# A change to a kernel

A Trainium2 kernel in raw Bass. Each change is traced through the code before it is run; then its result is given, and at the end why.

## The inputs

From the reference program:

~~~python
D_MODEL = 1024
BATCH = 1
SEQ = 256
DEPTH = 2
CHUNK = 64
N_MIXERS = 2
DA_HEADS = 8
DA_HEAD_DIM = 64
DA_V_DIM = 2 * DA_HEAD_DIM
DA_PROJ = 3 * DA_HEADS * 2 * DA_HEAD_DIM
Q_BLOCK = 128
GLA_HEADS = 4
GLA_KEY_WIDTH = D_MODEL // 2
GLA_VAL_WIDTH = D_MODEL
GLA_DK = GLA_KEY_WIDTH // GLA_HEADS
GLA_DV = GLA_VAL_WIDTH // GLA_HEADS
GLA_PROJ = 2 * GLA_KEY_WIDTH + 2 * GLA_VAL_WIDTH
GLA_GATE_RANK = 16
GLA_TAU = 16.0
FFN_DIM = 2816
N_EXPERTS = 8
TOP_K = 2
EXPERT_DIM = 3584
EXPERT_BLOCK = 256
NORM_EPS = 1e-6
kernel_name = "hybrid_diffattn_gla_moe_adaln_encoder"
_drawn_inputs = setup_inputs
def setup_inputs(seed: int = 0) -> dict:
    key = jax.random.key(seed)
    ks = iter(jax.random.split(key, 40))
    n_a = (DEPTH + 1) // 2
    n_b = DEPTH // 2
    D = D_MODEL
    def nrm(shape, scale):
        return jax.random.normal(next(ks), shape, jnp.float32) * scale
    def gain(shape):
        return 1.0 + nrm(shape, 0.05)
    return {
        "x": nrm((BATCH, SEQ, D), 1.0),
        "c": nrm((BATCH, D), 1.0),
        "ada_w": nrm((DEPTH, D, 6 * D), D ** -0.5),
        "ada_b": nrm((DEPTH, 6 * D), 0.02),
        "norm1_g": gain((DEPTH, D)),
        "norm2_g": gain((DEPTH, D)),
        "da_w_in": nrm((n_a, D, DA_PROJ), D ** -0.5),
        "da_q_gain": gain((n_a, 2, DA_HEAD_DIM)),
        "da_k_gain": gain((n_a, 2, DA_HEAD_DIM)),
        "da_lam_q1": nrm((n_a, DA_HEAD_DIM), 0.1),
        "da_lam_k1": nrm((n_a, DA_HEAD_DIM), 0.1),
        "da_lam_q2": nrm((n_a, DA_HEAD_DIM), 0.1),
        "da_lam_k2": nrm((n_a, DA_HEAD_DIM), 0.1),
        "da_subln_g": gain((n_a, DA_V_DIM)),
        "da_w_out": nrm((n_a, DA_HEADS * DA_V_DIM, D), (DA_HEADS * DA_V_DIM) ** -0.5),
        "gla_w_in": nrm((n_b, D, GLA_PROJ), D ** -0.5),
        "gla_w_a1": nrm((n_b, D, GLA_GATE_RANK), D ** -0.5),
        "gla_w_a2": nrm((n_b, GLA_GATE_RANK, GLA_KEY_WIDTH), GLA_GATE_RANK ** -0.5),
        "gla_b_a": nrm((n_b, GLA_KEY_WIDTH), 0.1),
        "gla_out_g": gain((n_b, GLA_DV)),
        "gla_w_out": nrm((n_b, GLA_VAL_WIDTH, D), GLA_VAL_WIDTH ** -0.5),
        "ffn_w1": nrm((n_a, D, FFN_DIM), D ** -0.5),
        "ffn_w3": nrm((n_a, D, FFN_DIM), D ** -0.5),
        "ffn_w2": nrm((n_a, FFN_DIM, D), FFN_DIM ** -0.5),
        "moe_router": nrm((n_b, D, N_EXPERTS), D ** -0.5),
        "moe_w1": nrm((n_b, N_EXPERTS, D, EXPERT_DIM), D ** -0.5),
        "moe_w3": nrm((n_b, N_EXPERTS, D, EXPERT_DIM), D ** -0.5),
        "moe_w2": nrm((n_b, N_EXPERTS, EXPERT_DIM, D), EXPERT_DIM ** -0.5),
    }
def setup_inputs(seed=0):
    import zlib
    import numpy as np
    out = dict(_drawn_inputs(seed))
    spreads = {}
    factors = {'da_k_gain': 3.006, 'da_lam_q1': 6.995, 'da_lam_k1': 8.0}
    for name, (base, spread) in spreads.items():
        noise = np.random.default_rng([zlib.crc32(name.encode()), seed]).standard_normal(out[name].shape)
        drawn = base * np.exp(spread * noise) if base else spread * noise
        out[name] = __import__('jax').numpy.asarray(drawn.astype(out[name].dtype))
    for name, factor in factors.items():
        out[name] = (out[name] * factor).astype(out[name].dtype)
    return out
~~~

## The kernel

This version passes the check below. Parts that the changes do not touch are left out, as marked.

~~~python
import math
from contextlib import ExitStack
import concourse.bass as bass
from concourse import mybir
ALU = mybir.AluOpType
ACT = mybir.ActivationFunctionType
AX_X = mybir.AxisListType.X
F32 = mybir.dt.float32
F32R = mybir.dt.float32r
I32 = mybir.dt.int32
P = 128
D = 1024
S = 256
TT = S // P
KT = D // P
# ... lines 16 to 29 left out
FW = 512
FPC = FW // P
ECW = [1024, 1024, 1024, 512]
# ... lines 33 to 36 left out
SLOTS = 6
SLOT = KT * FW
SUB = 1024
PPC = SLOT // SUB
PIECES = 5
OVER = 4
AHEAD = PIECES - 1
BASE = "ABABCBAB"
KINDS = BASE + "A" * OVER
PLACES = (NE - 1, 3, 1, 4, 0, 5, 2, 6)
HALF = 64
XT = 32
CAPS = {"A": P, "B": HALF, "C": P + XT}
SPREAD_BANKS = {"A": (2, 3, 4, 5), "B": (1, 3, 5, 7), "C": (2, 3, 5, 2)}
def stream_before_experts():
    ada = iter([("ada0", i) for i in range(4, 12)] + [("ada1", i) for i in range(12)])
    order = [("ada0", 2), ("ada0", 0), ("in0", 0), ("in0", 2), ("ada0", 3), ("ada0", 1)]
# ... lines 54 to 68 left out
def stream_of_expert(kind):
    order = []
# ... lines 71 to 78 left out
def build(nc, t):
    order = stream_before_experts()
    index = {key: i for i, key in enumerate(order)}
    PRE = len(order)
    orders = {kind: stream_of_expert(kind) for kind in CAPS}
    PER = len(orders["A"])
# ... lines 85 to 103 left out
    PT_AT = {"A": g_last["w3", 0] + 5, "C": g_last["w3", 1] + 4}
    XPT_AT = PT_AT["C"] + 4
    GAIN_AT = g_last["w3", 1] + 5
# ... lines 107 to 109 left out
    GATHER_AT = g_last["w3", ECH - 1] + 5
    LOW_AT = GATHER_AT + 3
    MORE_IN = 3
    LEFTS = {"A": 0, "B": 2 * PER, "C": 2 * PER // 3}
    GROUPS = [(0,), (1, 2), (3, 4), (5, 6), (7,)] + [(NE + o,) for o in range(OVER)]
    group_in = {group[0] - 1: g for g, group in enumerate(GROUPS) if 0 < group[0] < NE}
    SPLITS = [m for m in range(NE + OVER) if KINDS[m] != "B"]
# ... lines 117 to 124 stand in the diff
    ada_order = [k for k in order if k[0].startswith("ada") and k not in by_columns]
    ada_rank = {k: i + 1 for i, k in enumerate(ada_order)}
    ROOT = {"norm0": 0, "qk": 1, "sub": 9, "norm1": 13, "norm2": 14, "gla": 15, "norm3": 19}
    with ExitStack() as ctx:
        def sb(name, shape, dt=F32):
            return ctx.enter_context(nc.sbuf_tensor(name, shape, dt))
        def sem(name):
            return ctx.enter_context(nc.semaphore(name))
        with ExitStack() as of_mixers:
            def sb_mixer(name, shape):
                return of_mixers.enter_context(nc.sbuf_tensor(name, shape, F32))
            V = sb_mixer("V", [P, TT, D])
# ... lines 137 to 139 left out
            hT = sb_mixer("hT", [P, KT, S])
            halves = sb_mixer("halves", [P, P])
            dist = sb_mixer("dist", [P, S])
# ... lines 143 to 150 stand in the diff
        ident = sb("ident", [P, P])
        ones = sb("ones", [P, P])
        slot_no = sb("slot_no", [P, P])
        NPAR = 8 + 16 + 16 + 96 + 5
        C0, N1, N2, AB, QG = 0, 8, 24, 40, 136
        c_act = sb("c_act", [P, KT])
        lam = sb("lam", [P, 4])
        fold = sb("fold", [P, NE])
        mod = sb("mod", [P, 2, 48])
        ada_acc = sb("ada_acc", [P, 2, 1024])
        cols = sb("cols", [P, 4, KT])
        eps = sb("eps", [P, 4])
        gq = sb("gq", [P, 8])
        rstd = sb("rstd", [P, KT, S])
        with ExitStack() as of_work:
            work = of_work.enter_context(nc.sbuf_tensor("work", [P, 2, 2048], F32))
# ... lines 167 to 187 left out
        h_hi = sb("h_hi", [P, TT, D], F32R)
        Pm = sb("Pm", [P, TT, 2 * P], F32R)
# ... lines 190 to 194 left out
        psum = [ctx.enter_context(nc.psum_tensor(f"bank{i}", [P, 512], F32)) for i in range(8)]
        s_small = sem("s_small")
        s_xin = sem("s_xin")
        s_lamin = sem("s_lamin")
        s_late = sem("s_late")
        s_blank = sem("s_blank")
# ... lines 201 to 206 stand in the diff
        s_constv = sem("s_constv")
        s_tp = sem("s_tp")
        s_par = sem("s_par")
# ... lines 210 to 270 left out
        g_hi = sem("g_hi")
        g_lo = sem("g_lo")
        g_free = sem("g_free")
# ... lines 274 to 325 left out
        s_xt2 = sem("s_xt2")
        s_xa = sem("s_xa")
# ... lines 328 to 334 stand in the diff
        s_sct_end = sem("s_sct_end")
        s_add_end = sem("s_add_end")
# ... lines 337 to 378 left out
        before, lower_e = work[:, 1, 0:P], work[:, 1, P:P + NE * NE].rearrange("p (e o) -> p e o", e=NE)
# ... lines 380 to 382 left out
        hidx = work[:, 1, 512:1024].rearrange("p (b j n) -> p b j n", b=2, j=4)
        xb = work[:, 1, 1024:1536].rearrange("p (k n) -> p k n", k=KT)
# ... lines 385 to 390 stand in the diff
        o_lo = w_hi[:, 1:3, :].rearrange("p b (k s) -> p (b k) s", s=S)
        cmp_a = ada_acc[:, 0, 0:128].rearrange("p (t e o) -> p t e o", t=TT, e=NE)
# ... lines 393 to 425 left out
        def slot_view(i, k, n):
            return ring[:, i % SLOTS, 0:k * n].rearrange("p (k n) -> p k n", k=k)
        def expert_source(e, kind, i):
            what, c, part = orders[kind][i]
            own = slice(e, e + 1) if isinstance(e, int) else bass.ds(e, 1)
            if what == "w2":
                w = t["moe_w2"].rearrange("e (s k p) n -> s e p k n", p=P, k=FPC)
                return w[2 * c + part, own, :, :, :].rearrange("o p k n -> p (o k) n"), FPC, D
            n, c0 = ECW[c], 1024 * c
            if n == 1024:
                w = t["moe_" + what].rearrange("e (h k p) n -> e h p k n", p=P, k=FPC)
                return w[own, part, :, :, c0:c0 + n].rearrange("o p k n -> p (o k) n"), FPC, n
            w = t["moe_" + what].rearrange("e (k p) n -> e p k n", p=P)
            return w[own, :, :, c0:c0 + n].rearrange("o p k n -> p (o k) n"), KT, n
# ... lines 440 to 465 left out
        def p_tiles(h):
            hi, lo = ((w_hi[:, 2, :], w_hi[:, 3, :]), (w_hi[:, 4, :], w_lo[:, 0, :]),
                      (w_lo[:, 3, :], w_lo[:, 4, :]), (hg_1[0][:, 0, :], hg_1[0][:, 1, :]))[h % 4]
            return [w.rearrange("p (k n) -> p k n", k=4) for w in (hi, lo)]
        def pieces_of_fill(f):
            c, g = divmod(f - 16, 2)
            return 4 * c + (4 if c in BY_TOKENS else 2 * g + 2)
        def wait_filled(eng, f):
            if f < 16:
                eng.wait_ge(s_fill, f + 1)
            else:
                eng.wait_ge(g_free, pieces_of_fill(f))
        def o_place(k):
# ... lines 479 to 489 stand in the diff
            group = GROUPS[group_of(m)]
            first = 0 if m == group[0] else CAPS[KINDS[group[0]]]
            return slice(first, first + (HALF if KINDS[m] == "B" else P))
        def further_columns_of(m):
            first = columns_of(m).stop
            return slice(first, first + XT)
        def columns_in(g):
            return sum(CAPS[KINDS[m]] for m in GROUPS[g])
        def is_wide(g):
            return 0 < g < len(GROUPS) - OVER
        def gathered_bank(g, n):
# ... lines 501 to 507 stand in the diff
            return m if m < NE - 1 else m - 1
        def left_no(m, i, h):
            before = sum(LEFTS[KINDS[j]] for j in range(m))
            if KINDS[m] == "B":
                return before + 2 * i + h + 1
            return before + sum(what != "w3" for what, c, part in orders["C"][0:i + 1])
        def slots_done(m, i):
            return left_no(m, i, 1)
        def own_width(c):
# ... lines 517 to 537 stand in the diff
            sp.dma_start(x_rows, t["x"][0].rearrange("(t p) d -> p t d", p=P)).then_inc(s_xin, 16)
            def wait_used(key):
                kind, f = key
                if key in by_columns:
                    sp.wait_ge(s_row, by_columns.index(key) + 1)
                elif kind.startswith("ada"):
                    sp.wait_ge(ada_used, ada_rank[key])
                elif kind in ("w1", "w3", "w2"):
                    sp.wait_ge(lo_done, fpiece[kind, f, ffn_width(f) // P - 1] + 1)
                elif key in gkeys:
                    sp.wait_ge(g_lo, 4 * gkeys.index(key) + 4)
                else:
                    sp.wait_ge(s_fill, 2 * proj_rank[key])
            def load(i, key):
                if i >= SLOTS:
                    wait_used(order[i - SLOTS])
                src, k, n = source(key)
                sp.dma_start(slot_view(i, k, n), src).then_inc(landed[i % SLOTS], 16)
            def load_half(key, half):
                i = index[key]
                src, k, n = source(key)
                own = slice(4 * half, 4 * half + 4)
                signal = landed[i] if half else s_early[in_halves.index(key)]
                sp.dma_start(slot_view(i, k, n)[:, own, :], src[:, own, :]).then_inc(signal, 16)
            for i, key in enumerate(order):
                if key in in_halves:
                    load_half(key, 0)
                else:
                    load(i, key)
                if key == by_columns[3]:
                    for late in in_halves:
                        load_half(late, 1)
                if key == ("w1", 1):
                    sp.wait_ge(s_o, H)
                    sp.dma_start(ba_row[:, :], t["gla_b_a"][0:1, :].to_broadcast([P, 512])).then_inc(s_late, 16)
                    sp.dma_start(wa1[:, :, :], t["gla_w_a1"][0].rearrange("(k p) n -> p k n", p=P)).then_inc(s_late, 16)
                    sp.dma_start(wa2[:, :], t["gla_w_a2"][0]).then_inc(s_late, 16)
            sp.wait_ge(s_blank, 1)
            sp.dma_start(router[:, :, 0:NE], t["moe_router"][0].rearrange("(k p) n -> p k n", p=P)).then_inc(s_router, 16)
# ... lines 577 to 590 stand in the diff
                        ids.append(sp.value_load(ovi[0:1, j:j + 1], min_val=0, max_val=NE - 1))
        @block.gpsimd
        def _(pool):
# ... lines 594 to 633 left out
        def _(pe):
# ... lines 635 to 685 left out
            def half_project(key, ready, token_major, g, parts=(0, 1), inner=range(4)):
# ... lines 687 to 689 left out
                src, signal, base = ready
# ... lines 691 to 724 left out
            def by_halves(c, g, half, parts=(0, 1)):
                key = in_halves[c]
# ... lines 727 to 913 left out
            def ffn_out(f):
                n = ffn_width(f) // P
                for j in range(n):
                    q = fpiece["w2", f, j]
                    pe.wait_ge(s_hidl, f * FPC + j + 1)
# ... lines 919 to 921 left out
                    xhi, xlo = hid_hi[:, buf, j // 2, o:o + S], hid_lo[:, buf, j // 2, o:o + S]
# ... lines 923 to 949 left out
            def by_pieces(c, js=range(4), ks=range(KT)):
                x_hi, x_lo = (hg_hi, hg_lo) if c < 6 else (o_hi, o_lo)
                for j in js:
# ... lines 953 to 965 left out
                    else:
# ... lines 967 to 970 left out
                        for k in ks:
                            if q == 24:
                                pe.wait_ge(s_gn, k + 1)
                            at = k if c < 6 else o_place(k)
# ... lines 975 to 979 left out
                    if ks[-1] == KT - 1:
                        last.then_inc(g_free, 1)
            pe.wait_ge(g_lo, 2)
            for k in range(KT):
                pe.wait_ge(s_h, 16 + k + 1)
                for j in range(2):
# ... lines 986 to 990 left out
                    if k == KT - 1:
                        last.then_inc(g_free, 1)
# ... lines 993 to 1175 left out
            def slots_turned(m):
                if m < NE:
                    pe.wait_ge(s_gs, min(m, 1) + 1)
                if KINDS[m] != "B":
                    for tt in range(TT):
                        nc.tensor.transpose(psum[7][:, tt * P:(tt + 1) * P], Pm[:, tt, columns_of(m)].bitcast(F32), ident[:])
                copies_turned(psum[7], m, columns_of(m), HALF if KINDS[m] == "B" else P).then_inc(s_gg, 1)
            def copies_turned(out, m, own, width):
                for row in range(0, P, width):
                    rows = slice(row, row + width)
                    if width < P:
# ... lines 1187 to 1190 left out
                                  stop=(tt == TT - 1))
                return last
            def further_slots_turned(m):
# ... lines 1194 to 1202 stand in the diff
                    else:
                        pe.wait_ge(s_hdh, ECH * m)
                        pe.wait_ge(s_gl, group_of(m) + 1)
                n, width = (FPC, ECW[c]) if parts_of(c) == 2 else (KT, ECW[c])
                hw = own_width(c)
# ... lines 1208 to 1226 stand in the diff
                pe.wait_ge(s_xr, c + 1)
                bank = psum[6 if c else 5]
                for j in range(own_width(c) // P):
                    last = nc.tensor.transpose(bank[:, j * P:(j + 1) * P], xraw[:, j * P:(j + 1) * P], ident[:])
                last.then_inc(s_xtr, 1)
            def expert(m):
                kind = KINDS[m]
                hosts = 0 < m < NE
                for q in range(EQ):
                    i, p = divmod(q, PPC)
                    what, c, part = orders[kind][i]
# ... lines 1238 to 1262 left out
                    for j in range(SUB // 512):
                        if what == "w2":
                            f = 4 * part + p
                            xs = slice(f * P, (f + 1) * P)
                            xhi, xlo = hid_1[0][:, c % 2, xs], hid_1[1][:, c % 2, xs]
                            out = psum[2 + j]
                            first, end = c == 0 and f == 0, c == ECH - 1 and f == FPC - 1
# ... lines 1270 to 1276 stand in the diff
                            if m:
                                pe.wait_ge(s_gl, group_of(m) + 1)
                            else:
                                pe.wait_ge(s_gl_half, 1)
                        if m == 0 and q == PPC and j == 0:
                            pe.wait_ge(s_gl, 1)
                        cs = slice(j * 512, (j + 1) * 512)
                        mm(out[:, :], xhi, whi[:, cs], start=first, stop=False)
                        mm(out[:, :], xhi, wlo[:, cs], start=False, stop=False)
                        last = mm(out[:, :], xlo, whi[:, cs], start=False, stop=end)
                    last.then_inc(w_free, 1)
                    if kind == "C" and p == PPC - 1 and what == "w1":
# ... lines 1289 to 1317 left out
                    if q == GATHER_AT and m in group_in:
                        if kind == "C":
                            pe.wait_ge(s_hdl, ECH * (m + 1))
                            pe.wait_ge(s_xh, ECH)
                        gather(group_in[m], False)
                    if q == LOW_AT and m in group_in:
# ... lines 1324 to 1330 stand in the diff
                            pe.wait_ge(s_gl, group_of(m) + 1)
                        elif what == "w1":
                            pe.wait_ge(s_esl, ECH * m + c)
                        elif what == "w3":
                            pe.wait_ge(s_ea, ECH * m + c)
                        else:
                            if c == 0:
# ... lines 1338 to 1364 stand in the diff
                        spread(m - 1, "B")
                    if i in LIGHT_TURN:
# ... lines 1367 to 1411 left out
        def _(act):
# ... lines 1413 to 1418 left out
            def rows(dst, r0, src, n):
                act.dma_start(dst[r0:r0 + n, :], src).then_inc(s_small, 16)
# ... lines 1421 to 1441 left out
            def split_up_to(q_end):
                while tiles_done[0] <= min(q_end, FQ - 1):
                    q = tiles_done[0]
                    kind, f, j = fpieces[q]
                    wait_landed(act, index[kind, f])
# ... lines 1447 to 1449 left out
                    A(split_tile(w_hi, q), raw_tile(q), ACT.Copy).then_inc(hi_done, 1)
                    tiles_done[0] += 1
            def shift(n, tiles=range(KT)):
# ... lines 1453 to 1458 left out
                for k in tiles:
                    act.wait_ge(s_hp, 8 * n + k + 1)
                    if n in (1, 2):
                        A(hg_hi[:, k, :], sq[:, k, :], ACT.Identity, bias=mod[:, l, c + k:c + k + 1]).then_inc(s_nr, 1)
# ... lines 1463 to 1467 left out
            def root(dst, src, kind):
                A(dst, src, ACT.Sqrt, bias=eps[:, kind:kind + 1]).then_inc(s_root, 1)
# ... lines 1470 to 1476 left out
            for b in range(4):
                act.wait_ge(s_xt, b + 1)
                A(xT[:, 2 * b:2 * b + 2, :], psum[b][:, :], ACT.Copy).then_inc(s_x, 2)
# ... lines 1480 to 1482 left out
            def take_row(r):
                act.wait_ge(s_row, r + 1)
                A(ada_acc[:, r % 2, (r // 2) * FW:(r // 2 + 1) * FW], psum[ROW_BANKS[r]][:, :],
                  ACT.Copy).then_inc(s_rowe, 1)
# ... lines 1487 to 1522 left out
            def take_map(h):
                act.wait_ge(s_pt, h + 1)
                A(maps[:, h, :], psum[4][:, 0:3 * P], ACT.Copy).then_inc(s_pte, 1)
            def head_out(h):
# ... lines 1527 to 1530 left out
                A(oT[:, h, :], psum[o_bank(h)][:, 0:S], ACT.Copy).then_inc(s_oe, 1)
# ... lines 1532 to 1540 left out
            def p_split():
                h = p_done[0]
                wait_landed(act, index["out0", h % 4 // 2])
# ... lines 1544 to 1551 left out
                A(p_tiles(h)[0], p_raw(h), ACT.Copy).then_inc(p_hi, 1)
                p_done[0] += 1
            def round_heads(g):
                act.wait_ge(s_hn, g + 1)
                A(heads_hi[:, 2 * g:2 * g + 2, :], oT[:, 2 * g:2 * g + 2, :], ACT.Copy).then_inc(s_hr, 1)
# ... lines 1557 to 1616 left out
            for q, (what, f, j) in enumerate(fpieces):
                split_up_to(q + AHEAD)
                if what == "w3":
# ... lines 1620 to 1626 left out
                    A(hid_hi[:, f % 2, j // 2, o:o + S], prod_f[:, g % 4, :], ACT.Copy).then_inc(s_hidh, 1)
            g_done = [0]
            def g_split(q_end):
                while g_done[0] <= min(q_end, GQ - 1):
                    q = g_done[0]
                    if q % 4 == 0:
                        wait_landed(act, index[gkeys[q // 4]])
                    if q == 0:
                        act.wait_ge(w_free, PIECES + fpiece["w2", NCH - 2, FPC - 1] + 1)
                    elif q < GSLOTS:
                        act.wait_ge(w_free, PIECES + FQ)
                    else:
                        act.wait_ge(g_free, q - GSLOTS + 1)
                    if q == 17:
                        act.wait_ge(s_qd, 3)
                    A(g_tiles(q)[0], g_raw(q), ACT.Copy).then_inc(g_hi, 1)
# ... lines 1643 to 1657 left out
            A(a1T, psum[4][0:GLA_RANK, 0:S], ACT.Copy).then_inc(s_a1e, 1)
# ... lines 1659 to 1683 left out
            A(kdt[:, 4:8, :], psum[5][:, :], ACT.Copy).then_inc(s_kde, 1)
# ... lines 1685 to 1690 left out
            def take_head(g):
                act.wait_ge(s_go, g + 1)
                A(rstd[:, 2 * g:2 * g + 2, :], psum[6 + g % 2][:, :], ACT.Square)
                A(oT[:, 2 * g:2 * g + 2, :], psum[6 + g % 2][:, :], ACT.Copy).then_inc(s_goe, 1)
# ... lines 1695 to 1697 left out
            def round_head(g):
                act.wait_ge(s_of, g + 1)
                at = o_place(2 * g)
                A(o_hi[:, at:at + 2, :], oT[:, 2 * g:2 * g + 2, :], ACT.Copy).then_inc(s_oh, 1)
# ... lines 1702 to 1728 left out
            g_split(28)
            def split_to(Q_end, m_end):
                while tiles_done[0] <= min(Q_end, piece_no(m_end, EQ - 1)):
# ... lines 1732 to 1738 stand in the diff
            act.wait_ge(s_gn, 8)
            squares(3, range(0, 2))
            split_to(piece_no(0, 0), 0)
# ... lines 1742 to 1749 left out
            for n in range(4):
                act.wait_ge(s_xt2, n + 1)
                tt, half = divmod(n, 2)
                A(x_acc[:, tt, half * 512:(half + 1) * 512], psum[X_BANKS[n]][:, :], ACT.Copy).then_inc(s_xa, 1)
            shift(3)
            act.wait_ge(s_lgr, 1)
            A(logits, psum[6][:, 0:S], ACT.Copy).then_inc(s_lge, 1)
            for n in range(4):
                act.wait_ge(s_ht, n + 1)
                tt, half = divmod(n, 2)
                A(h_hi[:, tt, half * 512:(half + 1) * 512], psum[H_BANKS[n]][:, :], ACT.Copy).then_inc(s_hth, 1)
            act.wait_ge(s_lgm, 1)
            A(rt[:, 4, :], rt[:, 4, :], ACT.Exp).then_inc(s_rexp, 1)
            link(A(small[:, 1, 15:16], ones[:, 0:1], ACT.Silu))
            def gathered(g):
# ... lines 1765 to 1774 stand in the diff
                last.then_inc(s_gh, 1)
            def take_spread(m, host, n):
# ... lines 1777 to 1780 left out
                A(scattered[:, n % 2, :], psum[SPREAD_BANKS[host][n]][:, :], ACT.Copy).then_inc(s_scb, 1)
            def high_out(m):
                act.wait_ge(s_yt, out_no(m) + 1)
                act.wait_ge(s_gge, m + 1)
                if KINDS[m] == "B":
                    last = A(hid_1[0][:, 0, 0:512], y_raw[:, 0:512], ACT.Copy, scale=gcol[:, 0:1])
                else:
                    for half in range(2):
                        own = slice(half * 512, (half + 1) * 512)
                        last = A(hid_1[0][:, 0, own], y_raw[:, own], ACT.Copy, scale=gcol[:, 0:1])
                if KINDS[m] == "C":
                    act.wait_ge(s_ggxe, 1)
                    last = A(hid_1[0][:, 1, 0:512], y_rawx, ACT.Copy, scale=gcol[:, 1:2])
                last.then_inc(s_yh, 1)
            def take_slots(m):
                act.wait_ge(s_gg, m + 1)
# ... lines 1797 to 1807 stand in the diff
                m_end = m + 1 if m + 1 < NE and KINDS[m + 1] != "B" else m
                split_to(piece_no(m, AHEAD - 1), m_end)
                for q in range(EQ):
                    i, p = divmod(q, PPC)
# ... lines 1812 to 1816 left out
                    if q in SILU_AT[kind]:
# ... lines 1818 to 1824 left out
                        if kind == "C":
                            act.wait_ge(slot_left, slots_done(m, last_slot["C"]["w1", c]))
                            if c:
                                act.wait_ge(s_xtr, c)
                            A(xraw[:, 0:own_width(c)], psum[4][:, 0:own_width(c)], ACT.Copy).then_inc(s_xr, 1)
                    if q - 1 in TURN_AT:
# ... lines 1831 to 1836 left out
                        if kind == "C":
# ... lines 1838 to 1840 left out
                            A(hidx[:, turn % 2, 0:js, :], turned[:, :, 0:2 * XT], ACT.Silu).then_inc(s_xs, 1)
                    if q == PT_AT[kind] + 1:
                        take_slots(m)
                    if q == XPT_AT + 1 and kind == "C":
                        act.wait_ge(s_ggx, 1)
                        A(PmTX[:, :], psum[7][:, 0:S], ACT.Copy)
                        A(gcol[:, 1:2], psum[7][:, S:S + 1], ACT.Copy).then_inc(s_ggxe, 1)
# ... lines 1848 to 1856 left out
            def light(m):
# ... lines 1858 to 1860 left out
                for c in range(ECH):
                    act.wait_ge(slot_left, slots_done(m, last_slot["B"]["w1", c]))
# ... lines 1863 to 1865 left out
                    A(hidb[:, c % 2, 0:own_width(c)], psum[4][:, 0:own_width(c)], ACT.Copy).then_inc(s_hdh, 1)
                    if c == 0:
                        take_slots(m)
            def high_end():
                act.wait_ge(s_gge, NE)
                for half in range(2):
                    rows = slice(half * HALF, (half + 1) * HALF)
                    act.wait_ge(s_yt_end, half + 1)
                    A(hid_1[0][rows, 0, 0:512], y_raw[rows, 0:512], ACT.Copy, scale=gcol[rows, 0:1]).then_inc(s_yh_end, 1)
# ... lines 1875 to 1911 left out
        def _(dve):
# ... lines 1913 to 1938 left out
            def ada_steps(count):
                for _ in range(count):
                    chunk, k = divmod(ada_done[0], KT)
                    key = ada_order[chunk]
# ... lines 1943 to 1945 left out
                    if k == 0:
                        wait_landed(dve, index[key])
# ... lines 1948 to 1979 left out
            def normalise(n, tiles=range(KT)):
                r = sq[:, 0, :] if n == 3 else rstd[:, 0, :]
                if n == 3:
                    dve.wait_ge(g_free, GQ)
# ... lines 1984 to 2061 left out
            def low_heads(g):
                dve.wait_ge(s_hr, g + 1)
                pair = slice(2 * g, 2 * g + 2)
# ... lines 2065 to 2152 left out
            def low_hidden(k):
                dve.wait_ge(s_nr, k + 1)
                v.scalar_tensor_tensor(hg_lo[:, k, :], sq[:, k, :], mod[:, 0, 24 + k:25 + k],
                                       hg_hi[:, k, :].bitcast(F32), ALU.add, ALU.subtract).then_inc(s_h, 1)
# ... lines 2157 to 2194 left out
            def low_h(k):
                dve.wait_ge(s_nr, 8 + k + 1)
                v.scalar_tensor_tensor(hg_lo[:, k, :], sq[:, k, :], mod[:, 1, k:k + 1],
                                       hg_hi[:, k, :].bitcast(F32), ALU.add, ALU.subtract).then_inc(s_h, 1)
# ... lines 2199 to 2276 left out
            def low_head(g):
                dve.wait_ge(s_oh, g + 1)
                at = o_place(2 * g)
                v.tensor_tensor(o_lo[:, at:at + 2, :], oT[:, 2 * g:2 * g + 2, :],
                                o_hi[:, at:at + 2, :].bitcast(F32), ALU.subtract).then_inc(s_gn, 2)
# ... lines 2282 to 2429 left out
            def split_to(Q_end, m_end):
                while tiles_done[0] <= min(Q_end, piece_no(m_end, EQ - 1)):
                    Q = tiles_done[0]
                    r, q = divmod(Q - FQ, EQ)
                    dve.wait_ge(hi_done, Q + 1)
                    v.tensor_tensor(w_lo[:, moe_slot(Q), :], raw_piece(SPLITS[r], q), w_hi[:, moe_slot(Q), :].bitcast(F32),
                                    ALU.subtract).then_inc(lo_done, 1)
                    tiles_done[0] += 1
            def gathered(g):
# ... lines 2439 to 2441 left out
                    dve.wait_ge(s_gt, 2 * g + 2)
                for n in range(4 if is_wide(g) else 2):
# ... lines 2444 to 2450 stand in the diff
                    for m in GROUPS[g]:
                        if KINDS[m] == "B":
# ... lines 2453 to 2459 stand in the diff
                last.then_inc(s_gl, 1)
            def scaled_half(dst, bank, half):
                rows = slice(half * HALF, (half + 1) * HALF)
                return v.tensor_tensor(dst[rows, :], psum[bank][rows, :], g2bc[rows, half * 512:(half + 1) * 512], ALU.mult)
            def raw_out(m):
                if KINDS[m] != "A":
                    dve.wait_ge(slot_left, slots_done(m, PER - 1))
                if KINDS[m] != "B":
                    dve.wait_ge(w_free, PIECES + piece_no(m, EQ - 1) + 1)
                for half in range(2):
                    own = slice(half * 512, (half + 1) * 512)
                    if KINDS[m] == "B":
# ... lines 2472 to 2488 left out
            def out_end():
# ... lines 2490 to 2501 left out
                dve.wait_ge(slot_left, slots_done(NE - 1, PER - 1))
# ... lines 2503 to 2510 left out
            def expert(m):
# ... lines 2512 to 2515 left out
                for q in range(EQ):
# ... lines 2517 to 2528 left out
                    if q - 1 in TURN_AT:
# ... lines 2530 to 2537 left out
                        if kind == "C":
# ... lines 2539 to 2542 left out
                            v.tensor_tensor(own, own, turned[:, :, 2 * XT:4 * XT], ALU.mult).then_inc(s_xh, 1)
# ... lines 2544 to 2559 left out
            def light(m):
                raw_out(m - 1)
                low_out(m - 1)
                for c in range(ECH):
                    own = silu_e[:, 0, 0:own_width(c)]
                    dve.wait_ge(s_esl, ECH * m + c + 1)
                    dve.wait_ge(slot_left, slots_done(m, last_slot["B"]["w3", c]))
# ... lines 2567 to 2623 left out
~~~

## The check

Each version is built for the chip and then run in the instruction-level simulator with its race detector on. The run must end, and the outputs must be finite and agree with the reference within bounds. A version can fail by a data race, a semaphore race, a deadlock, NaN or inf, wrong values, a read of memory that it has not written, or a refusal by the build. The simulator fills memory that was never written with NaN and refuses most reads of bytes that still belong to an earlier tile.

## Change 1, to the kernel above

~~~diff
--- before.py
+++ after.py
@@ -117,8 +117,12 @@
     rank_of = {m: r for r, m in enumerate(SPLITS)}
     gkeys = [("in1", c) for c in range(6)] + [("out1", c) for c in range(2)]
     GQ = 4 * len(gkeys)
+    IN1 = [key for key in gkeys if key[0] == "in1"]
     BY_TOKENS = (2, 3)
     GSLOTS = 3
+    HALVES = 2 * SLOTS
+    BESIDE = ("x",)
+    HOMES = list(range(8)) + [HALVES + i for i in range(len(BESIDE))] + list(range(8, HALVES))
     proj_rank = {k: i + 1 for i, k in enumerate([k for k in order if k[0][:-1] in ("in", "out")])}
     by_columns = [k for k in order[0:6] if k[0] == "ada0"]
     in_halves = [k for k in order[0:6] if k[0] == "in0"]
@@ -143,8 +147,12 @@
             maps = sb_mixer("maps", [P, H, 3 * P])
         w_hi = sb("w_hi", [P, PIECES, SUB], F32R)
         w_lo = sb("w_lo", [P, PIECES, SUB], F32R)
-        hg_hi = sb("hg_hi", [P, KT, S], F32R)
-        hg_lo = sb("hg_lo", [P, KT, S], F32R)
+        with ExitStack() as of_norms:
+            hg_hi = of_norms.enter_context(nc.sbuf_tensor("hg_hi", [P, KT, S], F32R))
+            hg_lo = of_norms.enter_context(nc.sbuf_tensor("hg_lo", [P, KT, S], F32R))
+        tokens_hi = sb("tokens_hi", [P, 1, SUB], F32R)
+        beside_x = sb("beside_x", [P, 2 * SUB])
+        tokens_lo = sb("tokens_lo", [P, 1, SUB], F32R)
         hid_hi = sb("hid_hi", [P, 2, 2, FW], F32R)
         hid_lo = sb("hid_lo", [P, 2, 2, FW], F32R)
         ring = sb("ring", [P, SLOTS, SLOT])
@@ -201,6 +209,7 @@
         s_router = sem("s_router")
         landed = [sem(f"landed{i}") for i in range(SLOTS)]
         landed_second = [sem(f"landed_second{i}") for i in range(SLOTS)]
+        landed_beside = [sem(f"landed_beside{i}") for i in range(len(BESIDE))]
         s_ada = sem("s_ada")
         ada_used = sem("ada_used")
         s_const = sem("s_const")
@@ -328,7 +337,6 @@
         s_sct = sem("s_sct")
         s_scb = sem("s_scb")
         s_add = sem("s_add")
-        s_out = sem("s_out")
         s_yt_end = sem("s_yt_end")
         s_yh_end = sem("s_yh_end")
         s_eye_end = sem("s_eye_end")
@@ -385,6 +393,7 @@
         xc = work[:, 1, 1536:1792].rearrange("p (k n) -> p k n", k=KT)
         y_rawx = silu_e[:, 1, :]
         hid_1 = [w[:, :, :, :].rearrange("p c b n -> p c (b n)") for w in (hid_hi, hid_lo)]
+        beside = (beside_x,)
         hg_1 = [w[:, :, :].rearrange("p (b k) s -> p b (k s)", b=2) for w in (hg_hi, hg_lo)]
         heads_hi, heads_lo = [w[:, :, :, :].rearrange("p c b (h s) -> p (c b h) s", s=S) for w in (hid_hi, hid_lo)]
         o_hi = h_hi[:, :, :].rearrange("p t (k s) -> p (t k) s", s=S)
@@ -479,11 +488,18 @@
             return (k + 4) % KT
         def moe_slot(Q):
             return (Q + 2) % PIECES
-        def ring_slot(m, i):
-            return PRE + m * PER + i
+        def half_no(m, i, h):
+            return 2 * (m * PER + i) + h
+        def home(n):
+            at = HOMES[n % len(HOMES)]
+            return (PRE + at // 2) % SLOTS, at % 2, at - HALVES
+        def half_view(n, k, width):
+            r, h, further = home(n)
+            tile = beside[further] if further >= 0 else ring[:, r, h * 2 * SUB:(h + 1) * 2 * SUB]
+            return tile[:, 0:k * width].rearrange("p (k n) -> p k n", k=k)
         def raw_piece(m, q):
             i, p = divmod(q, PPC)
-            return ring[:, ring_slot(m, i) % SLOTS, p * SUB:(p + 1) * SUB]
+            return half_view(half_no(m, i, p // 2), 2, SUB)[:, p % 2, :]
         def group_of(m):
             return next(g for g, group in enumerate(GROUPS) if m in group)
         def columns_of(m):
@@ -501,7 +517,7 @@
             width = columns_in(g)
             return psum[(0, 1, 6, 7)[n]][:, 0:2 * width].rearrange("p (k c) -> p k c", k=2)
         def tokens_of(w, m, n):
-            return w[:, m % 2, :].rearrange("p (k c) -> p k c", k=KT)[:, 2 * n:2 * n + 2, :]
+            return w[:, 0, :].rearrange("p (k c) -> p k c", k=KT)[:, 2 * n:2 * n + 2, :]
         def piece_no(m, q):
             return FQ + rank_of[m] * EQ + q
         def out_no(m):
@@ -517,21 +533,23 @@
             return ECW[c] // 2
         def wait_landed(eng, i):
             eng.wait_ge(landed[i % SLOTS], 16 * (i // SLOTS + 1))
-        def wait_half(eng, at, h):
-            if h == 0:
-                wait_landed(eng, at)
-            else:
-                eng.wait_ge(landed_second[at % SLOTS], 16 * (at // SLOTS + 1 - len(range(at % SLOTS, PRE, SLOTS))))
-        def wait_left(eng, at, h):
-            m, i = divmod(at - PRE, PER)
+        def arrived(n):
+            r, h, further = home(n)
+            return landed_beside[further] if further >= 0 else (landed, landed_second)[h][r]
+        def wait_half(eng, n):
+            r, h, further = home(n)
+            before = len(range(r, PRE, SLOTS)) if further < 0 and h == 0 else 0
+            eng.wait_ge(arrived(n), 16 * (before + n // len(HOMES) + 1))
+        def wait_left(eng, n):
+            pair, h = divmod(n - len(HOMES), 2)
+            m, i = divmod(pair, PER)
             if KINDS[m] != "B":
                 eng.wait_ge(lo_done, piece_no(m, PPC * i + 2 * h + 1) + 1)
             if KINDS[m] != "A":
                 eng.wait_ge(slot_left, left_no(m, i, h))
-        def load_expert_half(eng, at, h, src, k, n):
-            own = slice(h * k // 2, (h + 1) * k // 2)
-            arrived = (landed, landed_second)[h][at % SLOTS]
-            eng.dma_start(slot_view(at, k, n)[:, own, :], src[:, own, :]).then_inc(arrived, 16)
+        def load_expert_half(eng, n, src, k, width):
+            own = slice(n % 2 * k // 2, (n % 2 + 1) * k // 2)
+            eng.dma_start(half_view(n, k // 2, width), src[:, own, :]).then_inc(arrived(n), 16)
         block = ctx.enter_context(nc.Block())
         @block.sync
         def _(sp):
@@ -577,14 +595,16 @@
             ids = [0]
             for m in range(NE):
                 for i in range(PER):
-                    at = ring_slot(m, i)
-                    if at - SLOTS < PRE:
-                        wait_used(order[at - SLOTS])
-                    src, k, n = expert_source(ids[m], KINDS[m], i)
+                    src, k, width = expert_source(ids[m], KINDS[m], i)
                     for h in range(2):
-                        if at - SLOTS >= PRE:
-                            wait_left(sp, at - SLOTS, h)
-                        load_expert_half(sp, at, h, src, k, n)
+                        n = half_no(m, i, h)
+                        if n >= len(HOMES):
+                            wait_left(sp, n)
+                        elif HOMES[n] >= HALVES:
+                            sp.wait_ge(g_free, 4 * len(IN1))
+                        elif HOMES[n] % 2 == 0:
+                            wait_used(order[PRE - SLOTS + HOMES[n] // 2])
+                        load_expert_half(sp, n, src, k, width)
                     if m == 0 and i >= PER - NE + 1:
                         j = len(ids)
                         sp.wait_ge(s_places, 1)
@@ -1194,9 +1214,9 @@
                 pe.wait_ge(s_gge, m + 1)
                 copies_turned(psum[7], m, further_columns_of(m), XT).then_inc(s_ggx, 1)
             def further_up(m, c, part):
-                at = [ring_slot(m, orders["C"].index((what, c, part))) for what in ("w1", "w3")]
-                wait_half(pe, at[1], 0)
-                wait_half(pe, at[1], 1)
+                at = [half_no(m, orders["C"].index((what, c, part)), 0) for what in ("w1", "w3")]
+                wait_half(pe, at[1])
+                wait_half(pe, at[1] + 1)
                 if part == 0:
                     if c:
                         pe.wait_ge(s_xr, c)
@@ -1208,19 +1228,20 @@
                 for kk in range(n):
                     k = 4 * part + kk
                     for g in range(4):
-                        w = slot_view(at[g // 2], n, width)
-                        last = mm(psum[4][XT * g:XT * (g + 1), 0:hw], xc[:, k, :], w[:, kk, g % 2 * hw:(g % 2 + 1) * hw],
+                        w = half_view(at[g // 2] + kk // (n // 2), n // 2, width)[:, kk % (n // 2), :]
+                        last = mm(psum[4][XT * g:XT * (g + 1), 0:hw], xc[:, k, :], w[:, g % 2 * hw:(g % 2 + 1) * hw],
                                   start=(k == 0), stop=(k == KT - 1))
                 last.then_inc(slot_left, 1)
             def further_down(m, c, part):
-                w = slot_view(ring_slot(m, orders["C"].index(("w2", c, part))), FPC, D)
+                at = half_no(m, orders["C"].index(("w2", c, part)), 0)
                 pe.wait_ge(s_xh, c + 1)
                 for p in range(PPC):
+                    w = half_view(at + p // 2, 2, D)[:, p % 2, :]
                     h, j = (part, p) if parts_of(c) == 2 else divmod(p, 2)
                     for half in range(2):
                         g = 2 * half + p % 2
                         last = mm(psum[5][XT * g:XT * (g + 1), :], hidx[:, c % 2, j, XT * h:XT * (h + 1)],
-                                  w[:, p, half * 512:(half + 1) * 512], start=(c == 0 and part == 0 and p < 2),
+                                  w[:, half * 512:(half + 1) * 512], start=(c == 0 and part == 0 and p < 2),
                                   stop=(c == ECH - 1 and p >= 2))
                 last.then_inc(slot_left, 1)
             def further_turned(m, c):
@@ -1270,7 +1291,7 @@
                         else:
                             k, o = (4 * part + p, j) if parts_of(c) == 2 else (2 * p + j, 0)
                             xs = slice(k * P, (k + 1) * P)
-                            xhi, xlo = hg_1[0][:, m % 2, xs], hg_1[1][:, m % 2, xs]
+                            xhi, xlo = tokens_hi[:, 0, xs], tokens_lo[:, 0, xs]
                             out = psum[(0 if what == "w1" else 6) + o]
                             first, end = k == 0, k == KT - 1
                         if q == 0 and j == 0:
@@ -1324,7 +1345,7 @@
                         gather(group_in[m], True)
             def light(m):
                 for i in range(PER):
-                    at = ring_slot(m, i)
+                    at = half_no(m, i, 0)
                     what, c, part = orders["B"][i]
                     if part == 0:
                         if what == "w1" and c == 0:
@@ -1338,27 +1359,27 @@
                                 pe.wait_ge(s_scb, 4 * m)
                             pe.wait_ge(s_hdh, ECH * m + c + 1)
                     if what == "w2":
-                        w = slot_view(at, FPC, D)
                         for p in range(PPC):
+                            w = half_view(at + p // 2, 2, D)[:, p % 2, :]
                             if p % 2 == 0:
-                                wait_half(pe, at, p // 2)
+                                wait_half(pe, at + p // 2)
                             h, j = (part, p) if parts_of(c) == 2 else divmod(p, 2)
                             x = hidb[:, c % 2, j * P + h * HALF:j * P + (h + 1) * HALF]
                             for half in range(2):
-                                last = mm(psum[2][half * HALF:(half + 1) * HALF, :], x, w[:, p, half * 512:(half + 1) * 512],
+                                last = mm(psum[2][half * HALF:(half + 1) * HALF, :], x, w[:, half * 512:(half + 1) * 512],
                                           start=(c == 0 and part == 0 and p == 0), stop=(c == ECH - 1 and p == PPC - 1))
                             if p % 2:
                                 last.then_inc(slot_left, 1)
                     else:
                         n, hw = FPC if parts_of(c) == 2 else KT, own_width(c)
-                        w = slot_view(at, n, ECW[c])
                         for kk in range(n):
                             k = 4 * part + kk
+                            w = half_view(at + kk // (n // 2), n // 2, ECW[c])[:, kk % (n // 2), :]
                             if kk % (n // 2) == 0:
-                                wait_half(pe, at, kk // (n // 2))
+                                wait_half(pe, at + kk // (n // 2))
                             for h in range(2):
                                 last = mm(psum[0 if what == "w1" else 6][h * HALF:(h + 1) * HALF, 0:hw], xb[:, k, :],
-                                          w[:, kk, h * hw:(h + 1) * hw], start=(k == 0), stop=(k == KT - 1))
+                                          w[:, h * hw:(h + 1) * hw], start=(k == 0), stop=(k == KT - 1))
                             if (kk + 1) % (n // 2) == 0:
                                 last.then_inc(slot_left, 1)
                     if i == 1:
@@ -1732,7 +1753,7 @@
                     Q = tiles_done[0]
                     r, q = divmod(Q - FQ, EQ)
                     if q % 2 == 0:
-                        wait_half(act, ring_slot(SPLITS[r], q // PPC), q % PPC // 2)
+                        wait_half(act, half_no(SPLITS[r], q // PPC, q % PPC // 2))
                     act.wait_ge(w_free, Q + 1)
                     A(w_hi[:, moe_slot(Q), :], raw_piece(SPLITS[r], q), ACT.Copy).then_inc(hi_done, 1)
                     tiles_done[0] += 1
@@ -1765,10 +1786,10 @@
                 act.wait_ge(s_gt, 2 * g + 1)
                 for n in range(4 if is_wide(g) else 2):
                     if not is_wide(g):
-                        last = A(hg_1[0][:, GROUPS[g][0] % 2, n * 512:(n + 1) * 512], psum[n][:, :], ACT.Copy)
+                        last = A(tokens_hi[:, 0, n * 512:(n + 1) * 512], psum[n][:, :], ACT.Copy)
                         continue
                     for m in GROUPS[g]:
-                        own = xb[:, 2 * n:2 * n + 2, :] if KINDS[m] == "B" else tokens_of(hg_1[0], m, n)
+                        own = xb[:, 2 * n:2 * n + 2, :] if KINDS[m] == "B" else tokens_of(tokens_hi, m, n)
                         last = A(own, gathered_bank(g, n)[:, :, columns_of(m)], ACT.Copy)
                         if KINDS[m] == "C":
                             last = A(xc[:, 2 * n:2 * n + 2, :], gathered_bank(g, n)[:, :, further_columns_of(m)], ACT.Copy)
@@ -1797,11 +1818,11 @@
                 A(PmT[:, :], psum[7][:, 0:S], ACT.Copy)
                 A(gcol[:, 0:1], psum[7][:, S:S + 1], ACT.Copy).then_inc(s_gge, 1)
             def load_over(e, m, i):
-                at = ring_slot(m, i)
-                src, k, n = expert_source(e, "A", i)
+                src, k, width = expert_source(e, "A", i)
                 for h in range(2):
-                    wait_left(act, at - SLOTS, h)
-                    load_expert_half(act, at, h, src, k, n)
+                    n = half_no(m, i, h)
+                    wait_left(act, n)
+                    load_expert_half(act, n, src, k, width)
             def expert(m, over=None):
                 kind = KINDS[m]
                 hosts = 0 < m < NE
@@ -2444,7 +2465,7 @@
                     if not is_wide(g):
                         if g == 0 and n == 1:
                             dve.wait_ge(s_gt, 2)
-                        last = v.tensor_copy(hg_1[1][:, GROUPS[g][0] % 2, n * 512:(n + 1) * 512], psum[6 + n][:, :])
+                        last = v.tensor_copy(tokens_lo[:, 0, n * 512:(n + 1) * 512], psum[6 + n][:, :])
                         if g == 0 and n == 0:
                             last.then_inc(s_gl_half, 1)
                         continue
@@ -2453,7 +2474,7 @@
                             own = xb[:, 2 * n:2 * n + 2, :]
                             last = v.tensor_tensor(own, own, gathered_bank(g, n)[:, :, columns_of(m)], ALU.add)
                         else:
-                            last = v.tensor_copy(tokens_of(hg_1[1], m, n), gathered_bank(g, n)[:, :, columns_of(m)])
+                            last = v.tensor_copy(tokens_of(tokens_lo, m, n), gathered_bank(g, n)[:, :, columns_of(m)])
                         if KINDS[m] == "C":
                             own = xc[:, 2 * n:2 * n + 2, :]
                             last = v.tensor_tensor(own, own, gathered_bank(g, n)[:, :, further_columns_of(m)], ALU.add)
~~~

### Trace

1. The hunks, in diff order:
   - Constants: `IN1`, `HALVES`=12, `BESIDE`, `HOMES`=[0..7, 12, 8, 9, 10, 11], 13 entries.
   - SBUF: `hg_hi` and `hg_lo` move into a closed stack. `tokens_hi`, `beside_x` and `tokens_lo` follow.
   - Semaphores: `landed_beside` added, `s_out` removed.
   - `beside` tuple.
   - `ring_slot` becomes `half_no`/`home`/`half_view`, and `raw_piece` goes through them.
   - `tokens_of` loses `m % 2`.
   - `arrived`, `wait_half`, `wait_left` and `load_expert_half` take a half number.
   - SP expert loads.
   - PE `further_up`, `further_down`, expert operands and `light`.
   - ACT `split_to`, `gathered` and `load_over`.
   - DVE `gathered`.

2. Space. `hg_hi` is 8·256·4 = 8192 bytes, and so is `hg_lo`: 16384 together. The successors take 4096 + 8192 + 4096 = 16384. After the stack closes, `hid_hi` begins where it began before, so there is no growth. If freed space is taken again in order, `tokens_hi` covers the first half of `hg_hi`, `beside_x` the second half of `hg_hi` and the first half of `hg_lo`, and `tokens_lo` the second half of `hg_lo`. One semaphore comes and one goes. No printed line uses `s_out`; the omitted lines cannot be judged.

3. Are 13 homes distinct, and is the ring address right? `home(n)` gives r = (PRE + at//2) % 6 and h = at % 2. For at 0..11 these are six slots times two halves. For at 12, `further` = 0 selects `beside_x`, [P, 2048] elements. A half holds k//2 · width: 2·1024 for FPC pieces and 4·512 for the 512-wide chunk, both 2048. A ring half is 2·SUB = 2048, and SLOT is 8·512 = 4096. All in bounds.

4. First trips on SP. n=0: `HOMES[0]`=0 is even, so `wait_used(order[PRE - 6])`; that key's slot is (PRE-6)%6 = PRE%6, the slot `home` returns. n=1: at 1 is odd, no wait, but the same queue has just waited for the same slot. n=7 ends at=7. n=8: at=12, `sp.wait_ge(g_free, 4 * len(IN1))` = 24. n=9: at=8, `wait_used(order[PRE - 2])`; n=10 rides on it. n=11: at=10, `order[PRE - 1]`; n=12 rides on it. Source halves: n%2 equals h because `half_no` is even plus h, so n=9 loads the second half of i=4 into ring half 0. Home parity and source parity now differ, and only `home` decides the address. That is consistent.

5. Later trips. n=13: pair, h = divmod(0, 2), so it waits for half 0 of expert 0: `lo_done >= piece_no(0, 1) + 1`. The previous tenant of `HOMES[0]` is n=0, so this fits. n=42 (m=1, i=0): n-13 = 29 → pair 14, h=1, still m=0, piece 4·14+3 = 59. n=335, the last on SP (m=7): n-13 = 322 → pair 161, m=7, i=14, h=0, kind B: `slot_left >= left_no(7, 14, 0)`. `light` increments `slot_left` once per half, matching 2i+h+1. For kind C both waits stand, and `left_no` counts each `further_up`/`further_down` up to i. DVE waits `hi_done` before each `lo_done`, so `lo_done` also covers ACT's read of the raw piece.

6. Do the landing counts fit? `wait_half` at h=0 adds `before` = the preloads of ring slot r, each worth 16 on `landed[r]`. The split early keys put one half on `s_early` and one on `landed`, still one per slot. After that each home receives one DMA per 13 halves: threshold 16·(before + n//13 + 1). `landed_second` and `landed_beside` start at zero and `before` is 0. n=8 waits `landed_beside[0]` 16; n=21 waits 32. The Trainium skill warns that two DMAs in flight on one semaphore can fill each other's count. Here a home's next DMA is issued only after readers that themselves waited for the earlier landing, so only one is in flight per semaphore. SP and ACT both feed these semaphores, but ACT's first load (n=336) waits through `wait_left` for n=323's readers.

7. `beside_x` against `hg_*`. Can PE still be reading `hg_hi`/`hg_lo` when n=8 lands? `x_hi, x_lo = (hg_hi, hg_lo) if c < 6 else (o_hi, o_lo)`: only the six in1 keys read them there. Each piece ends with `last.then_inc(g_free, 1)`, and the first two pieces increment in their own loop. The split ring waits `g_free, q - GSLOTS + 1`, which presumes increments in q order, so 24 means all in1 pieces. Matmuls complete in program order by the Trainium skill. The writers, `shift` for n in (1, 2), `low_hidden` and `low_h`, precede via `s_h`. The matmuls feeding `a1T` and the body of `shift(3)` are omitted; nothing printed has either touching `hg_*` after piece 24. The earlier `p_tiles` use of `hg_1` belongs to out0.

8. Can the 24-wait close a cycle on SP? All in1 and out1 loads were issued earlier in `order`, and the router load too. in1 pieces need no expert load. `wait_used` for out1 keys asks for up to `g_lo` 32, reached by the same mixer chain. Expert loads beyond n=12 need expert 0's splits, whose first halves are already issued. `further_up` needs a w1 and a w3 together; 13 halves give no less room than 12. No cycle.

9. Single token buffer. Is an old value overwritten while read? `KINDS` is ABABCBAB then AAAA. Token users are 0, 2, 4, 6 and 8..11; the first four all had index m%2 = 0 already, so only 9 and 11 lose their alternate half. `gather(group_in[m], False)` follows the last w3 piece by 5, and ACT writes only after `s_gt`, incremented by PE after those reads. DVE writes `tokens_lo` after `s_gt` 2g+2. Groups 5..8 are not in `group_in`, so the overflow gathers sit in omitted PE code. Non-wide evacuation reads banks 0, 1, 6 and 7, which are the w1/w3 accumulators; such a gather likely runs after the previous expert's w1/w3 matmuls. The order follows PE's in-order completion; the exact call is not printed.

10. First token write for group 0: `tokens_hi` overlays `hg_hi`, last read before `g_free` 24, and ACT waits `s_gt` 1, later on PE. `tokens_lo` is written by DVE under `s_gt` 2. Expert 0 waits `s_gl_half` or `s_gl` before reading, as printed. The PE reads name `tokens_hi` and `tokens_lo`, the same names that are written.

11. Weight views. `further_up`: n=4, kk=3 → half at+1, row 1; n=8, kk=5 → half at+1, row 1 of 4. Correct. It waits for both w3 halves; w1 arrived because PE consumed its split pieces. `further_down`: p=3 → half at+1, row 1, its arrival covered by w2's splits. `light`: `wait_half(pe, at + p // 2)` precedes the matmuls; the view taken above it is only an address. `raw_piece` at width 512: piece p holds rows 2p and 2p+1, matching k = 2p+j. Raw operands are F32 as the ring was, tokens F32R as `hg` was; all are SBUF.

12. `load_over` on ACT: can its wait block ACT's own splits? It formerly waited for the half 12 earlier and now for the one 13 earlier, an older event on the same monotone counters. The wait is weaker, never later, so no new block. For m=8, i=0, h=0: n-13 = 323 → pair 161, h=1, m=7, i=14, `slot_left`. Valid.

13. No fault was found. The riskiest access is the DMA of n=8 into `beside_x` over `hg_hi`/`hg_lo`; `sp.wait_ge(g_free, 4 * len(IN1))` closes it for every printed reader. What remains is omitted code: a late reader of `hg_*`, a use of `s_out`, the overflow gathers. The forecast is a pass.

Verdict before the run: it passes the check (chance of passing: 84 in 100).

### Result

The version passed the check. It also gave the right result on a Trainium2 chip.

## Why change 1 passed

A near version failed with a data race:

~~~text
RaceCondition: Single-core race (core 0)
WRITE(ring) without proper synchronization with prior op READ(ring) which is DVE instruction #575, but this WRITE is only synchronized with DVE instructions through #568. The current op is SDMA packets on HWDGE queue of SP (qSPDynamicHW) engines 0,1,2,3,4,5,6,7,8,9,10,11,12,13,14,15 (#74 on engine 0).
Prior Instruction I-17503 : DVE TensorTensor wait:S[g_hi]>=25 out=[dt.float32r@hid_lo_set:[[2048, 128], [1, 1024]]] in=[dt.float32@ring_set+8192:[[24576, 128], [512, 8], [1, 128]], dt.float32@hid_hi_set:[[2048, 128], [1, 1024]]] op=AluOpType.subtract  update:S[g_lo]++1
[cut]
~~~

From that version to this one:

~~~diff
--- before.py
+++ after.py
@@ -603,5 +603,5 @@
                         elif HOMES[n] >= HALVES:
                             sp.wait_ge(g_free, 4 * len(IN1))
-                        elif h == 0:
+                        elif HOMES[n] % 2 == 0:
                             wait_used(order[PRE - SLOTS + HOMES[n] // 2])
                         load_expert_half(sp, n, src, k, width)
~~~

One home put in at place 8 of `HOMES`, against two halves per load, means `HOMES[n] % 2` and `h` part company after n=8. n=9 is a second half (h=1) but goes to home 8, ring half 0 of the slot that `order[PRE - 2]` last used. The line that keeps it right is `elif HOMES[n] % 2 == 0:`, so n=9 reaches `wait_used(order[PRE - 2])`; n=11 likewise waits for `order[PRE - 1]`, and n=10 and n=12 ride on those waits.

The near version tested `elif h == 0:`. There n=9 issued with nothing newer than n=8's `g_free` 24, which covers pieces 0 to 23. The message's reader waits `S[g_hi]>=25`, which is piece 24, the first piece of `("out1", 0)`. It reads `ring_set+8192` in rows of 24576; as elements at 4096 per slot that is slot 2, all eight k rows. The write is likely n=9: the message does not name its home, and the tail of `order` is left out. For this key `wait_used` asks `g_lo` 28, which includes that subtraction's increment.

The rule is in the code and the message: a DMA may overwrite a ring half only after the readers of its previous contents have signalled.

The trace in hindsight. The forecast was right. Step 4 decided it: "n=9: at=8, `wait_used(order[PRE - 2])`", with "Home parity and source parity now differ"; that is where the near version broke, though step 13 ranked n=8 first. Step 10 is too broad in "`tokens_lo` is written by DVE under `s_gt` 2": for group 0 the printed `dve.wait_ge(s_gt, 2)` stands under `if g == 0 and n == 1:`, so the wait before the first half (n=0) rests on left-out lines. Recounted: n=42 gives pair 14, h=1, piece 59; n=335 gives pair 161, m=7, i=14; n=21 asks 32. Steps 2, 7 and 9 rested on left-out lines: uses of `s_out`, readers of `hg_hi` and `hg_lo` after piece 24 and the `g_free` order, and the overflow gathers. The pass settles these for the simulator, the overflow gathers only if they ran; the correct chip run adds only that the result came out right there.

To carry over. When loads rotate over an odd number of homes, choose the wait for the previous contents by the home written, not by the parity of the load, and run the first trips past the inserted home.
